# A change to a kernel

A Trainium2 kernel in raw Bass. Each change is traced through the code before it is run; then its result is given, and at the end why.

## The inputs

From the reference program:

~~~python
D_MODEL = 1024
BATCH = 1
SEQ = 128
DEPTH = 2
DEC_BATCH = 1
DEC_SEQ = 512
PAST_LEN = 128
GRID_W = 64
HEAD_DIM = 64
N_Q_HEADS = 8
N_KV_HEADS = 2
Q_PER_KV = N_Q_HEADS // N_KV_HEADS
ATTN_W = N_Q_HEADS * HEAD_DIM
KV_W = N_KV_HEADS * HEAD_DIM
WINDOW = 128
BLOCK = 128
ATTN_SCALE = 0.125
ROPE_THETA = 10000.0
NEG = -1e30
RWKV_HEADS = 4
RWKV_W = RWKV_HEADS * HEAD_DIM
DECAY_RANK = 64
ICLR_RANK = 64
GATE_RANK = 128
SHIFT_WIDTH = 3
DECAY_SCALE = 0.6065306597126334
GN_EPS = 64e-5
RWKV_IN_W = 3 * RWKV_W + GATE_RANK + 2 * DECAY_RANK + 2 * ICLR_RANK
RWKV_SPLITS = (RWKV_W, 2 * RWKV_W, 3 * RWKV_W, 3 * RWKV_W + GATE_RANK,
               3 * RWKV_W + GATE_RANK + 2 * DECAY_RANK)
FNET_GROUPS = 4
FNET_W = FNET_GROUPS * HEAD_DIM
MIX_W = ATTN_W + RWKV_W + FNET_W
IN_W = ATTN_W + 2 * KV_W + RWKV_IN_W + FNET_W
IN_SPLITS = (ATTN_W, ATTN_W + KV_W, ATTN_W + 2 * KV_W, ATTN_W + 2 * KV_W + RWKV_IN_W)
D_FF = -(-8 * D_MODEL // (3 * 256)) * 256
RMS_EPS = 1e-6
~~~

The reference program's inputs, by name, type and shape:

~~~text
x_prompt: float32 [1, 128, 1024]
x_sample: float32 [1, 512, 1024]
cache_k: float32 [1, 2, 128, 2, 64]
cache_v: float32 [1, 2, 128, 2, 64]
state_rwkv: float32 [1, 2, 2, 4, 64, 64]
c: float32 [1, 1024]
c_ctx: float32 [1024]
w_ada: float32 [2, 1024, 6144]
b_ada: float32 [2, 6144]
norm_mix_g: float32 [2, 1024]
norm_ffn_g: float32 [2, 1024]
w_in: float32 [2, 1024, 2176]
w_out: float32 [2, 1024, 1024]
attn_sink: float32 [2, 8]
rwkv_shift_w: float32 [2, 3, 1152]
rwkv_w0: float32 [2, 2, 256]
rwkv_w_up: float32 [2, 2, 64, 256]
rwkv_a0: float32 [2, 2, 256]
rwkv_a_up: float32 [2, 2, 64, 256]
rwkv_g_up: float32 [2, 128, 256]
rwkv_k_k: float32 [2, 256]
rwkv_k_a: float32 [2, 256]
rwkv_r_k: float32 [2, 4, 64]
rwkv_ln_g: float32 [2, 256]
rwkv_ln_b: float32 [2, 256]
ffn_w_in: float32 [2, 1024, 5632]
ffn_w_out: float32 [2, 2816, 1024]
norm_final_g: float32 [1024]
~~~

## The kernel

This version passes the check below. Parts that the changes do not touch are left out, as marked.

~~~python
import math
import numpy as np
import concourse.bass as bass
from concourse import mybir
from contextlib import ExitStack
D = 1024
NC_ = 128
NL = 512
T = NL + NC_
DEPTH = 2
KT = D // 128
DFF = 2816
# ... lines 13 to 176 left out
    def __init__(self, sem, per_layer, primed=0):
        self.sem, self.per, self.made, self.primed = sem, per_layer, 0, primed
# ... lines 179 to 181 left out
    def upto(self, l, n):
        assert l * self.per + n + self.primed > 0
        return l * self.per + n + self.primed
# ... lines 185 to 190 left out
        self.eng, self.sem, self.n = eng, sem, 0
# ... lines 192 to 195 left out
def build(nc, I, O):
# ... lines 197 to 201 left out
    MUL, ADD, SUB, MAX = ALU.mult, ALU.add, ALU.subtract, ALU.max
    ctx = ExitStack()
    with ctx:
# ... lines 205 to 211 left out
        def sem(name):
            return ctx.enter_context(nc.semaphore(name))
# ... lines 214 to 218 left out
        with ExitStack() as states:
            MN, *St = [states.enter_context(nc.sbuf_tensor(n_, s_, f32)) for n_, s_ in (
# ... lines 221 to 234 left out
        cvec = sb("cvec", [128, 16])
# ... lines 236 to 252 left out
        with ExitStack() as small:
            kcT, ckv, kvout, s0in, BN1 = [small.enter_context(nc.sbuf_tensor(n_, s_, f32)) for n_, s_ in (
# ... lines 255 to 337 left out
        sq = ush[:, 4:6, :]
# ... lines 339 to 351 left out
        ps = [PS[:, i, :] for i in range(8)]
# ... lines 353 to 380 left out
        sq_ready = sig("sq_ready", 2 * KT)
        sq_used = sig("sq_used", 2 * (KT - 1))
# ... lines 383 to 405 left out
        s_ps, s_sb = sig("s_ps", NATT), sig("s_sb", 2 * NATT)
        nsink_ready = sig("nsink_ready", 1)
        p_exp = sig("p_exp", 2 * NATT)
        den_diag = sig("den_diag", NATT)
        pt_ps, pt_sb = sig("pt_ps", 2 * NATT), sig("pt_sb", 2 * NATT)
        pv_done = sig("pv_done", NATT)
        o_sb = sig("o_sb", NATT)
        mn_zero = sem("mn_zero")
        ctx_zero = sig("ctx_zero", 1)
        n2 = NPAIR
        s0_ps = sig("s0_ps", 4, primed=1)
        s0_sb = sig("s0_sb", 4)
        tok_ps, tok_sb = sig("tok_ps", n2), sig("tok_sb", n2)
        prod_ps, lp_sb, diag_sb, t0_sb = (sig(x_, n2) for x_ in ("prod_ps", "lp_sb", "diag_sb", "t0_sb"))
        xy_ps, xy_sb = sig("xy_ps", 6 * n2), sig("xy_sb", 6 * n2)
        p1_ps, p1_sb = sig("p1_ps", 5 * n2), sig("p1_sb", 5 * n2)
        ug_ps, ug_sb = sig("ug_ps", n2), sig("ug_sb", n2)
        qmn_ps, qmn_sb = sig("qmn_ps", n2), sig("qmn_sb", n2)
        nstep = sum(1 for g in GROUPS for s in chain_steps(g) if needs_state(s[5], s[2]))
        st_ps, st_sb = sig("st_ps", nstep), sig("st_sb", nstep)
        y_ps, y_sb = sig("y_ps", n2), sig("y_sb", n2)
        fin_ps, fin_sb, fin_st = sig("fin_ps", 1), sig("fin_sb", 1), sig("fin_st", 128)
        ysq_ready = sig("ysq_ready", 2)
        nsum_ready = sig("nsum_ready", 2)
        root_done = sig("root_done", 2)
        rms_inv = sig("rms_inv", 2)
        var_inv = sig("var_inv", 2)
        ft_done = sig("ft_done", 2)
        hid_sig = sig("hid_sig", NPLAIN)
        h_full = sig("h_full", KT)
        t_sum, t_high, t_split = sig("t_sum", 4), sig("t_high", 4), sig("t_split", 4)
        s_sum = sig("s_sum", 4 * NFAST)
        bh_ready, bl_ready = sig("bh_ready", 7 * NFAST), sig("bl_ready", 7 * NFAST)
        sp_done = sig("sp_done", 7 * NFAST)
        ps_copied = sig("ps_copied", 3 * NFAST)
        ps_taken = sig("ps_taken", 4 * NFAST)
# ... lines 442 to 448 stand in the diff
        def acc_item(name):
            i = ITEM_AT[name]
            return i, ps[i % 2], ps[2 + i % 2]
        def post_item(name):
            i = POST_AT[name]
            return i, ps[4 + 2 * (i % 2)], ps[5 + 2 * (i % 2)]
        def post_taken(e, l, name):
            i = POST_AT[name]
            e.wait_ge(post_free[i % 2].sem, post_free[i % 2].upto(l, i // 2 + 1))
        def taken(e, l, name):
            i = ITEM_AT[name]
            e.wait_ge(acc_free[i % 2].sem, acc_free[i % 2].upto(l, i // 2 + 1))
        def layer_before(e, l):
            for f in acc_free:
                e.wait_ge(f.sem, f.upto(l, 0))
        def unit_weights(l, u):
            _, ck, g, nk = UNITS[u]
            raw_w = chunk_at((l,) + ck)[:, 0:2 * nk * 128].rearrange("p (k c) -> p k c", k=nk)
            if u < 2:
                flat = h_lo[:, 4 * u:4 * u + 4, :].rearrange("p k t -> p (k t)")
                parts = [flat[:, nk * 128 * i:nk * 128 * (i + 1)].rearrange("p (k c) -> p k c", k=nk) for i in range(2)]
            elif u == NPROJ:
                parts = [rows_[:, 0:2, :].rearrange("p a t -> p (a t)")[:, 0:nk * 128].rearrange("p (k c) -> p k c", k=nk)
                         for rows_ in (row_lo[:, 13:15, :], in_lo[:, 4:6, :])]
            else:
                if u < NPROJ:
                    flat = (win0, win1)[u % 2].rearrange("p i c -> p (i c)")
                elif u == FFN0 + 2:
                    flat = wsplit
                elif u < FFN0 + 2 * NPLAIN:
                    flat = UNIT_AT[u % 2]
                else:
                    flat = F2_AT[(u - FFN0 - 2 * NPLAIN) % KT % 3]
                parts = [flat[:, nk * 128 * i:nk * 128 * (i + 1)].rearrange("p (k c) -> p k c", k=nk) for i in range(2)]
            return (l,) + ck, raw_w[:, :, 128 * g:128 * g + 128], parts[0], parts[1]
        def fast_slot(si, q):
# ... lines 485 to 501 left out
        def fast_in(q):
            first, second, left, right = slice(0, 4), slice(4, 8), slice(0, TH), slice(TH, T)
# ... lines 504 to 509 left out
        def params(e, l):
            e.wait_ge(par_ready.sem, par_ready.upto(l, 0))
            def prm(at, n, src):
                e.dma_start(prow[at:at + n, :], src.rearrange("(a p) -> a p", p=128)).then_inc(ld_prow[l], 16)
            prm(PR_ADA, 48, I["b_ada"][l])
            prm(PR_NMIX, 8, I["norm_mix_g"][l])
            prm(PR_NFFN, 8, I["norm_ffn_g"][l])
            for j in range(3):
                prm(PR_SHIFT + 9 * j, 9, I["rwkv_shift_w"][l, j])
            for d in range(2):
                prm(PR_W0 + 2 * d, 2, I["rwkv_w0"][l, d])
                prm(PR_A0 + 2 * d, 2, I["rwkv_a0"][l, d])
            prm(PR_KK, 2, I["rwkv_k_k"][l])
            prm(PR_KA, 2, I["rwkv_k_a"][l])
            prm(PR_RK, 2, I["rwkv_r_k"][l].rearrange("h d -> (h d)"))
            prm(PR_LNG, 2, I["rwkv_ln_g"][l])
            prm(PR_LNB, 2, I["rwkv_ln_b"][l])
        block = ctx.enter_context(nc.Block())
        @block.sync
        def _(e):
# ... lines 530 to 556 left out
            for n, (l, kind, i) in enumerate(CHUNKS):
# ... lines 558 to 564 left out
                if (kind, i) == ("f1", 0) and l + 1 < DEPTH:
                    params(e, l + 1)
# ... lines 567 to 577 left out
                def src(w, c0, n_):
                    return w[l, :, c0:c0 + n_].rearrange("(k p) c -> p k c", p=128)
# ... lines 580 to 583 left out
                    w_ = 256 if i < 4 else 128
                    e.dma_start(dst[:, :, 0:w_], src(I["w_in"], 768 + 256 * i, w_)).then_inc(done, 16)
                elif kind == "q":
                    for j in range(2):
                        for g in range(2):
                            e.dma_start(dst[:, :, 128 * j + 64 * g:128 * j + 64 * g + 64],
                                        src(I["w_in"], 128 * i + 64 * j + 256 * g, 64)).then_inc(done, 16)
                elif kind in ("k", "v", "fn"):
                    c0 = {"k": 512, "v": 640, "fn": 1920 + 128 * i}[kind]
                    e.dma_start(dst[:, :, 0:128], src(I["w_in"], c0, 128)).then_inc(done, 16)
                elif kind == "wo":
                    wo = I["w_out"]
                    c0 = 256 * i
                    for g in range(2):
                        e.dma_start(dst[64 * g:64 * g + 64, 0:4, :],
                                    wo[l, 256 * g:256 * g + 256, c0:c0 + 256].rearrange(
                                        "(k p) c -> p k c", p=64)).then_inc(done, 16)
                    e.dma_start(dst[:, 4:8, :], wo[l, 512:1024, c0:c0 + 256].rearrange(
                        "(k p) c -> p k c", p=128)).then_inc(done, 16)
                elif kind == "f1":
                    for g in range(2):
                        e.dma_start(dst[:, :, 128 * g:128 * g + 128],
                                    src(I["ffn_w_in"], DFF * g + 128 * i, 128)).then_inc(done, 16)
                else:
                    a, b = PARTS[i // 4]
                    c0 = 256 * (i % 4)
                    e.dma_start(ring[:, sl, 0:(b - a) * 256].rearrange("p (k c) -> p k c", k=b - a),
                                I["ffn_w_out"][l, 128 * a:128 * b, c0:c0 + 256].rearrange(
                                    "(k p) c -> p k c", p=128)).then_inc(done, 16)
            e.wait_ge(sp_done.sem, sp_done.upto(DEPTH - 1, 7 * NFAST))
            e.dma_start(grow, I["norm_final_g"].partition_broadcast(128)).then_inc(ld_grow, 16)
            for t in range(5):
                e.wait_ge(y_act if t % 2 else y_dve, t // 2 + 1)
                dst = O["y_s"][0, 128 * t:128 * t + 128, :] if t < 4 else O["y_p"][0]
                e.dma_start(dst, xo[:, t, :]).then_inc(y_stored, 16)
            e.wait_ge(y_stored, 80)
# ... lines 620 to 631 stand in the diff
                def weight_low(u):
                    _, raw_w, hi, lo = unit_weights(l, u)
                    e.wait_ge(wh_ready.sem, wh_ready.upto(l, u + 1))
                    nc.gpsimd.tensor_tensor(lo, raw_w, hi, SUB).then_inc(wl_ready(), 1)
                weight_low(0)
                weight_low(1)
                if l == 0:
                    e.dma_start(masks[:, :, :], I["t_masks"]).then_inc(ld_tab, 16)
                    e.dma_start(lvl[:, :, :, :], I["t_lvl"]).then_inc(ld_tab, 16)
                    e.dma_start(attmask[:, :], I["t_attmask"]).then_inc(ld_tab, 16)
                    e.dma_start(reset[:, :], I["t_reset"]).then_inc(ld_tab, 16)
                layer_before(e, l)
                nc.gpsimd.memset(raw[:, :, 0:1], 0.0)
                nc.gpsimd.memset(raw[:, :, 513:514], 0.0)
                nc.gpsimd.memset(raw[:, :, 642:643], 0.0).then_inc(pads_zero(), 1)
                for u in range(2, UNIT_OF[("q", 2)]):
                    weight_low(u)
                e.wait_ge(ld_rope.sem, ld_rope.upto(l, 16))
                for r in range(5):
                    weight_low(UNIT_OF[("q", 2)] + r)
                    dst = qt[:, r, 0:NL] if r < 4 else kt[:, 0:NL]
                    e.wait_ge(rot_raw.sem, rot_raw.upto(l, r + 1))
                    nc.gpsimd.tensor_tensor(dst, raw[:, r % 2, 0:NL], rope[:, 0, :], MUL).then_inc(rot_cos(), 1)
                weight_low(NPROJ - 1)
                taken(e, l, ("kvT", 0))
                e.dma_start(O["new_k"][0, l].rearrange("s h d -> s (h d)"), kvout[:, :]).then_inc(kv_stored(16), 16)
                e.dma_start(O["new_v"][0, l].rearrange("s h d -> s (h d)"), vtok[:, 512:640]).then_inc(kv_stored(16), 16)
                e.wait_ge(conv_out.sem, conv_out.upto(l, 9))
                e.wait_ge(acc_ready.sem, acc_ready.upto(l, ITEM_AT[("w", 0, 0)] + 1))
                for t in range(2):
                    nc.gpsimd.tensor_scalar(rate[t], ush[:, 2 + t, :], par[:, PR_KK + t:PR_KK + t + 1], None,
                                            MUL).then_inc(kk_raw(), 1)
                for t in range(2):
                    own.after(nc.gpsimd.tensor_tensor(bon[t], ush[:, t, :], ush[:, 2 + t, :], MUL))
                    nc.gpsimd.tensor_scalar(bon[t], bon[t], par[:, PR_RK + t:PR_RK + t + 1], None,
                                            MUL).then_inc(rk_prod(), 1)
# ... lines 668 to 687 left out
                state_in(0)
                by_r_and_rate(0)
                unit_diagonals(0)
                state_in(1)
                for g in range(1, 4):
                    unit_diagonals(g)
                e.wait_ge(fin_sb.sem, fin_sb.upto(l, 1))
                for t in range(2):
                    for d in range(2):
                        for g in range(2):
                            e.dma_start(O["new_s"][0, l, d, 2 * t + g],
                                        stout[:, t, d, 64 * g:64 * g + 64]).then_inc(fin_st(16), 16)
                unit_diagonals(4)
                def add_squares(la, which, k):
                    e.wait_ge(sq_ready.sem, sq_ready.upto(la, which * KT + k + 1))
                    nc.gpsimd.tensor_tensor(sq[:, 1, :], sq[:, 1, :], sq[:, 0, :], ADD).then_inc(sq_pair(), 1)
                for u in range(NPROJ, FFN0):
                    weight_low(u)
                    k = u - NPROJ - 2
                    if k in PAIR_ENDS:
                        add_squares(l, 1, k)
                e.wait_ge(fin_st.sem, fin_st.upto(l, 128))
                e.wait_ge(kv_stored.sem, kv_stored.upto(l, 32))
                for u in range(FFN0, NUNIT):
                    weight_low(u)
                    k = u - (NUNIT - KT) - 2
                    if k in PAIR_ENDS:
                        add_squares(l + 1, 0, k)
        @block.tensor
        def _(e):
            mm = nc.tensor.matmul
            tr = nc.tensor.transpose
            e.wait_ge(ld_const, 16 * 3)
            tr(ps[6][:, 0:16], crow, ident[0:16, 0:16]).then_inc(xT_ps, 1)
            for t in range(5):
                e.wait_ge(ld_x[t], 16)
# ... lines 724 to 730 stand in the diff
                    last.then_inc(xT_ps, 1)
            e.wait_ge(c_ready, 3)
            def quarters(out, w, k, n, v):
                for c in range(4):
                    last = mm(out[32 * c:32 * c + 32, 0:QW], w, v[:, QW * c:QW * c + QW], start=(k == 0), stop=(k == n - 1))
                return last
            def spread(lat, cx, v):
                for at, n, c in ((0, QW, 0), (QW, QW, 1), (2 * QW, QW, 2), (3 * QW, NL - 3 * QW, 3), (NL, NC_, 3)):
                    w = mats[:, 5 + c, :]
                    out = cx[:, at - NL:at - NL + n] if at >= NL else lat[:, at:at + n]
                    last = mm(out, w, v[:, at - QW * c:at - QW * c + n], start=True, stop=True)
                return last
            for l in range(DEPTH):
                def begin(name):
                    i, lat, cx = acc_item(name)
                    e.wait_ge(acc_free[i % 2].sem, acc_free[i % 2].upto(l, i // 2))
                    return lat, cx
                def chunk(name, of=None):
                    key = (l if of is None else of,) + name
                    landed(e, key)
                    return chunk_at(key)
                def both(lat, cx, w, k, n, v):
# ... lines 753 to 759 stand in the diff
                def pair_part(which, k):
                    if k < KT - 2 and k not in PAIR_ENDS:
                        return
                    la = l if which else l + 1
                    if k in PAIR_ENDS:
                        e.wait_ge(sq_pair.sem, sq_pair.upto(l, (0 if which else 3) + k // 2 + 1))
                        quarters(ps[5], onesD[:, 0:32], k - 1, KT, sq[:, 1, :]).then_inc(sq_used(2), 2)
                    else:
                        norm_part(la, which, k)
                def last_part(k):
                    if k in PAIR_ENDS:
                        e.wait_ge(sq_pair.sem, sq_pair.upto(l, 3 + k // 2 + 1))
                    else:
                        e.wait_ge(sq_ready.sem, sq_ready.upto(DEPTH, k + 1))
                    if k in PAIR_ENDS or k >= KT - 2:
                        for at, c0, step in ((0, 0, 128), (128, NL, 0)):
                            for c in range(4):
                                last = mm(ps[5][32 * c:32 * c + 32, at:at + 128], onesD[:, 0:32],
                                          sq[:, k % 2, c0 + step * c:c0 + step * c + 128],
                                          start=(k == 1 and at == 0), stop=(k == KT - 1), skip_group_check=True)
                        last.then_inc((sq_used if k < KT - 1 else nsum_ready).sem, 2 if k in PAIR_ENDS else 1)
                    if k >= 1:
                        e.wait_ge(xo_sb, k)
                    for t in range(5):
                        out = ps[4 + 2 * (k % 2)][:, 128 * t:128 * t + 128] if t < 4 else ps[7][:, 0:128]
                        last = tr(out, x[:, k, 128 * t:128 * t + 128], ident)
                    last.then_inc(xo_ps, 1)
                def warm(n):
                    for _ in range(n):
                        mm(ps[6][:, 0:256], ident, mats[:, 0:2, :], start=True, stop=True)
                def inverse(which):
                    lat, cx = begin(("inv", which))
                    if l == 0 and which == 0:
                        lat, cx = FIRST_INV
                    e.wait_ge(rms_inv.sem, rms_inv.upto(l, which + 1))
                    spread(lat, cx, rot[:, 0:QW]).then_inc(acc_ready(), 1)
                def ada_rows(j, la):
                    if j >= 2:
                        e.wait_ge(mrow_sb.sem, mrow_sb.upto(la, j - 1))
                    bank = ps[6 + j % 2]
                    w = [chunk(("ada", 2 * j + i), la)[:, 0:2048].rearrange("p (k c) -> p k c", k=KT) for i in range(2)]
# ... lines 801 to 806 left out
                def ada_cols(j, la):
                    e.wait_ge(mrow_sb.sem, mrow_sb.upto(la, j + 1))
                    bank, at = (ps[4], 8 * ADA_BLOCK[j]) if j < 4 else (ps[5], 8 * j)
                    last = mm(bank[:, at:at + 8], mrow[:, :],
                              ident.rearrange("p (g s) -> p g s", g=4)[:, :, 0:2], start=True, stop=True)
                    last.then_inc(mcol_ps(), 1)
# ... lines 813 to 840 left out
                        last.then_inc(acc_ready(), 1)
                def first_two(u):
                    on_high = [(k, p) for k in range(KT) for p in (0, 1)]
                    on_low = [(k, 2) for k in range(KT)]
                    unit(u, on_high, 3 * KT)
                    unit(u + 1, on_high, 3 * KT)
                    unit(u, on_low, 3 * KT, len(on_high))
                    unit(u + 1, on_low, 3 * KT, len(on_high))
                def whole(u):
                    nk = UNITS[u][3]
                    unit(u, [(k, p) for k in range(nk) for p in range(3)], 3 * nk)
                def product(si, q):
                    n, w_hi, w_lo = fast_slot(si, q)
                    v_hi, v_lo, _ = fast_in(q)
                    bank = ps[5] if q in (A12, S1_, S4_) else ps[6 + si % 2]
                    e.wait_ge(bl_ready.sem, bl_ready.upto(l, 7 * si + q + 1))
                    if si == 0 and q in T_AT:
                        e.wait_ge(t_split.sem, t_split.upto(l, T_AT[q] + 1))
                    if q == A11 and si >= 2:
                        e.wait_ge(ps_taken.sem, ps_taken.upto(l, 4 * (si - 1)))
                    if q == A12 and si >= 1:
                        e.wait_ge(ps_taken.sem, ps_taken.upto(l, 4 * (si - 1) + 3))
                    if q in (S2_, S3_, S4_):
                        e.wait_ge(ps_copied.sem, ps_copied.upto(l, 3 * si + {S2_: 1, S3_: 2, S4_: 3}[q]))
                    if q in (S1_, A22):
                        e.wait_ge(ps_taken.sem, ps_taken.upto(l, 4 * si + {S1_: 1, A22: 2}[q]))
                    for k in range(4):
                        for p in range(3):
                            last = mm(bank[:, 0:TH], (w_lo if p == 1 else w_hi)[:, k, :],
                                      (v_lo if p == 2 else v_hi)[:, k, :],
                                      start=(q in (A11, A12, S1_) and k == 0 and p == 0),
                                      stop=(k == 3 and p == 2), skip_group_check=True)
                    last.then_inc(sp_done(), 1)
                def small():
                    e.wait_ge(ld_prow[l], 16 * 15)
                    lat, cx = begin(("small", 0))
# ... lines 877 to 889 stand in the diff
                    warm(8)
                else:
                    small()
                def swap(r):
                    if r >= 2:
                        e.wait_ge(swap_read.sem, swap_read.upto(l, r - 1))
                    e.wait_ge(rot_raw.sem, rot_raw.upto(l, r + 1))
                    mm(ps[6 + r % 2][:, :], swapm, raw[:, r % 2, 0:NL], start=True, stop=True).then_inc(swap_ps(), 1)
                if l > 0:
                    warm(4)
                if l > 0:
                    inverse(0)
                warm(4)
                if l > 0:
                    first_two(0)
                else:
                    for k0 in (0, KT // 2):
                        on_high = [(k, p) for k in range(k0, k0 + KT // 2) for p in (0, 1)]
                        on_low = [(k, 2) for k in range(k0, k0 + KT // 2)]
                        unit(0, on_high, 3 * KT, 3 * k0)
                        unit(1, on_high, 3 * KT, 3 * k0)
                        if k0 == 0:
                            ada_rows(2, l)
                            ada_rows(3, l)
                            e.wait_ge(h_scaled.sem, h_scaled.upto(l, KT // 2))
                            ada_cols(2, l)
                        unit(0, on_low, 3 * KT, 3 * k0 + KT)
                        if k0 == 0:
                            ada_cols(3, l)
                        unit(1, on_low, 3 * KT, 3 * k0 + KT)
                ada_rows(4, l)
                for m in range(2, 9):
                    whole(UNIT_OF[("rw", m)])
                    if m % 2 == 0:
                        ada_cols(3 + m // 2, l)
                    if m % 2 == 1:
# ... lines 926 to 998 left out
                ada_cols(8, l)
# ... lines 1000 to 1005 left out
                ada_cols(9, l)
# ... lines 1007 to 1009 left out
                ada_cols(10, l)
                ada_rows(11, l)
                lora_rows("a", 1)
                ada_cols(11, l)
                def attention(first, last_pair, items_before):
                    for q_ in range(2):
                        e.wait_ge(acc_free[q_].sem, acc_free[q_].upto(l, (items_before + 1 - q_) // 2))
                    def scores(m):
# ... lines 1018 to 1021 left out
                        for kind, t, nt in key_runs(b):
                            w = 128 * nt
                            for g in range(2):
                                r = slice(64 * g, 64 * g + 64)
# ... lines 1026 to 1071 left out
                rows_of = (slice(0, 64), slice(64, 128))
# ... lines 1073 to 1076 left out
                def recurrence(first, last_group, items_before, pairs_before):
                    for q_ in range(2):
                        e.wait_ge(acc_free[q_].sem, acc_free[q_].upto(l, (items_before + 1 - q_) // 2))
                    e.wait_ge(o_sb.sem, o_sb.upto(l, pairs_before))
                    halves = [(hd, ck, rows_of[ck], rows_of[1 - ck]) for hd in range(2) for ck in range(2)]
                    def products(g, n):
# ... lines 1083 to 1085 left out
                        tiles = [(hd, rows_of[hd], rows_of[ck], rows_of[1 - ck],
                                  slice(128 * t + 64 * ck, 128 * t + 64 * ck + 64)) for ck in range(2) for hd in range(2)]
# ... lines 1088 to 1095 left out
                    def token_tiles(g, n):
# ... lines 1097 to 1102 left out
                        c = slice(128 * t, 128 * t + 128)
# ... lines 1104 to 1118 left out
                    for g in range(first, last_group):
# ... lines 1120 to 1173 left out
                        for n, (p, ht, d, t) in enumerate(group):
                            e.wait_ge(ug_sb.sem, ug_sb.upto(l, base + n + 1))
                            quads = [(rows_of[hd], hd, ps[2 * p + ck], rows_of[ck], slice(64 * hd, 64 * hd + 64))
# ... lines 1177 to 1260 left out
                for m in range(2, KT):
                    unit(NPROJ + m, early + late, 3 * KT)
                    pair_part(1, m - 2)
                    if ahead and m == 3:
                        ada_cols(0, ahead)
                        ada_rows(1, ahead)
                    if ahead and m == 5:
                        ada_cols(1, ahead)
                        ada_rows(2, ahead)
                pair_part(1, KT - 2)
                if ahead:
                    ada_cols(2, ahead)
                    ada_rows(3, ahead)
                else:
                    warm(4)
                pair_part(1, KT - 1)
                warm(3)
                inverse(1)
                warm(4)
                first_two(FFN0)
                if ahead:
                    ada_cols(3, ahead)
                for u in range(FFN0 + 2, FFN0 + 2 * NPLAIN):
                    whole(u)
                for part in range(len(PARTS)):
                    for si in fast_pairs(part):
                        for q in range(7):
                            product(si, q)
                    for m in range(KT):
                        whole(UNIT_OF[("f2", m, part)])
                        if part == len(PARTS) - 1 and m > 0:
                            if ahead:
                                pair_part(0, m - 1)
                            else:
                                last_part(m - 1)
                if ahead:
                    warm(4)
                    pair_part(0, KT - 1)
                else:
                    last_part(KT - 1)
            e.wait_ge(root_done.sem, root_done.upto(DEPTH, 1))
            mm(ps[5][:, 256:260], rot[:, 0:128], mats[:, 5:9, 0], start=True, stop=True)
            mm(ps[5][:, 260:261], rot[:, 128:256], mats[:, 5, 0:1], start=True, stop=True).then_inc(rcol_ps, 1)
# ... lines 1304 to 1320 stand in the diff
                act(sq[:, k % 2, :], x[:, k, :], ACT.Square).then_inc(sq_ready() if l < DEPTH else sq_ready.sem, 1)
            def load_root_table():
                act(root_table[:, :], eps[:, 0:1], ACT.Sqrt)
            def norm_root(l, which):
                e.wait_ge(nsum_ready.sem, nsum_ready.upto(l, which + 1))
                act(rot[:, 0:QW], ps[5][:, 0:QW], ACT.Sqrt, bias=eps[:, 0:1]).then_inc(
                    root_done(), 1)
            def norm_shift(l, which):
                dst = h_hi if which else in_hi
                for k in range(KT):
                    e.wait_ge(h_scaled.sem, h_scaled.upto(l, which * KT + k + 1))
                    for s, (a, b) in enumerate(STREAMS):
# ... lines 1333 to 1339 stand in the diff
                    e.wait_ge(acc_ready.sem, acc_ready.upto(l, i + 1))
# ... lines 1341 to 1348 stand in the diff
                    act(par[:, :], lat[:, 0:NPR], ACT.Copy).then_inc(free(), 1)
                    taken(e, l, ("small", 0))
                    act(omka[:, :], par[:, PR_KA:PR_KA + 2], ACT.Copy, scale=-1.0, bias=1.0).then_inc(par_ready(), 1)
                def weight_high(u, of=None):
                    name = UNITS[u][0]
                    if name[0] == "f2":
                        _, m, part = name
                        if m == 0:
                            e.wait_ge(bl_ready.sem, bl_ready.upto(l, 7 * fast_pairs(part)[-1] + S4_ + 1))
                        elif m < 3:
                            e.wait_ge(sp_done.sem, sp_done.upto(l, 7 * (fast_pairs(part)[-1] + 1)))
                        else:
                            e.wait_ge(acc_ready.sem, acc_ready.upto(l, ITEM_AT[("f2", m - 3, part)] + 1))
                    elif u >= 2 and u != FFN0 + 2:
                        e.wait_ge(acc_ready.sem, acc_ready.upto(l, ITEM_AT[UNITS[u - 2][0]] + 1))
                    key, raw_w, hi, lo = unit_weights(l if of is None else of, u)
                    landed(e, key)
                    act(hi, raw_w, ACT.Copy).then_inc(wh_ready(), 1)
                if l == 0:
                    weight_high(0)
                    weight_high(1)
                norm_shift(l, 0)
                e.wait_ge(pads_zero.sem, pads_zero.upto(l, 1))
                def ada_rows(j, la):
                    e.wait_ge(ada_done.sem, ada_done.upto(la, 2 * j + 2))
                    e.wait_ge(mcol_ps.sem, mcol_ps.upto(la, j))
                    act(mrow[:, :], ps[6 + j % 2][:, 0:128], ACT.Copy).then_inc(mrow_sb(), 1)
                for m in range(9):
                    weight_high(m + 2)
                    free, lat, cx = ready(("rw", m))
                    if m >= 2:
                        e.wait_ge(conv_out.sem, conv_out.upto(l, m - 1))
                    act(raw[:, m % 2, 1:TH + 1], lat[:, 0:TH], ACT.Copy)
                    act(raw[:, m % 2, TH + 1:NL + 1], cx[:, 0:NL - TH], ACT.Copy)
                    act(raw[:, m % 2, NL + 2:T + 2], cx[:, NL - TH:TH], ACT.Copy)
                    w1 = par[:, PR_SHIFT + 9 + m:PR_SHIFT + 10 + m]
# ... lines 1385 to 1459 left out
                for t in range(2):
                    e.wait_ge(kk_raw.sem, kk_raw.upto(l, t + 1))
                    act(rate_sq[t], rate[t], ACT.Square).then_inc(kk_sq(), 1)
# ... lines 1463 to 1566 left out
                for t in range(2):
                    post_taken(e, l, ("mean", t))
                    act(e01[:, t, :], ush[:, 2 + t, :], ACT.Square).then_inc(ysq_ready(), 1)
# ... lines 1570 to 1579 left out
                for k in range(KT):
# ... lines 1581 to 1585 left out
                    norm_square(l, 1, k)
# ... lines 1587 to 1658 left out
                for part in range(len(PARTS)):
# ... lines 1660 to 1674 left out
                        e.wait_ge(hid_split.sem, hid_split.upto(l, NPLAIN + si))
                        product_copy(si, S2_, E2, own_x)
                        block_ahead(si, S2_, 5)
                        product_copy(si, S1_, G5[:, :], ps[5])
                        block_ahead(si, S1_, 5)
                        if ends:
                            weight_high(f2)
                        block_ahead(si, S3_, 5)
                        block_ahead(si, S4_, 5)
                        left_or_right_silu(si, 3, E2)
                        block_ahead(si, A22, 5)
                    pair_high(si, tile)
                    weight_high(f2 + 1)
                    if final:
                        load_root_table()
                    for m in range(KT):
                        if m + 2 < KT:
                            weight_high(f2 + m + 2)
                        elif final and ahead:
                            weight_high(m + 2 - KT, ahead)
                        if final:
                            taken(e, l, ("f2", m, part))
                            norm_square(l + 1, 0, m)
                    if not final:
                        for n in range(5):
                            block_high(FAST[part + 1], n)
            e.wait_ge(nsum_ready.sem, nsum_ready.upto(DEPTH, 1))
            act(rot[:, 0:256], ps[5][:, 0:256], ACT.Sqrt, bias=eps[:, 0:1]).then_inc(root_done.sem, 1)
            e.wait_ge(rcol_sb, 1)
            e.wait_ge(xo_sb, KT)
            for t in (1, 3):
                act(xo[:, t, :], xo[:, t, :], ACT.Copy, scale=rcol[:, t:t + 1]).then_inc(y_act, 1)
        @block.vector
        def _(e):
            own = Own(e, dve_own)
            V = nc.vector
# ... lines 1711 to 1721 stand in the diff
                g = par[:, (PR_NMIX, PR_NFFN)[which]:(PR_NMIX, PR_NFFN)[which] + 8][:, k].unsqueeze(2).to_broadcast(
                    [128, k.stop - k.start, 2])
                V.scalar_tensor_tensor(gain[:, which, k, :], mod[:, n + k.start:n + k.stop, :], 1.0, g,
                                       ADD, MUL).then_inc(gain_ready(), 1)
                e.wait_ge(gain_ready.sem, gain_ready.upto(l, 3 if which else part + 1))
            def mod_half(l, part):
                e.wait_ge(mcol_ps.sem, mcol_ps.upto(l, 2 * part + 2))
                for at in (4 * part, 8 + 4 * part):
                    own.after(V.tensor_tensor(mod[:, at:at + 4, :],
                                              ps[4][:, 2 * at:2 * at + 8].rearrange("p (m s) -> p m s", s=2),
                                              par[:, PR_ADA + at:PR_ADA + at + 4].unsqueeze(2).to_broadcast([128, 4, 2]),
                                              ADD))
                gains(l, 0, part)
            def norm_inverse(l, which):
                e.wait_ge(root_done.sem, root_done.upto(l, which + 1))
                V.reciprocal(rot[:, 0:QW], rot[:, 0:QW]).then_inc(rms_inv(), 1)
            def norm_scale(l, which, tiles, low=True):
                i, lat, cx = acc_item(("inv", which))
                e.wait_ge(acc_ready.sem, acc_ready.upto(l, i + 1))
                first = l == 0 and which == 0
                if first:
                    lat, cx = FIRST_INV
                for k in tiles:
                    for s, (a, b) in enumerate(STREAMS):
                        last = V.scalar_tensor_tensor(h[:, k, a:b], x[:, k, a:b], gain[:, which, k, s:s + 1],
                                                      (lat[:, :], cx[:, 0:NC_])[s], MUL, MUL)
                    last.then_inc(h_scaled(), 1)
                if tiles[-1] == KT - 1:
                    e.wait_ge(h_scaled.sem, h_scaled.upto(l, which * KT + KT))
                    if not first:
                        e.sem_inc(acc_free[i % 2](), 1)
                if low:
                    for k in tiles:
                        low_part(l, which, k)
            def low_part(l, which, k):
                hi, lo = (h_hi, h_lo) if which else (in_hi, in_lo)
                e.wait_ge(h_ready.sem, h_ready.upto(l, which * KT + k + 1))
                for s, (a, b) in enumerate(STREAMS):
# ... lines 1760 to 1766 stand in the diff
                    e.wait_ge(acc_ready.sem, acc_ready.upto(l, i + 1))
                    return acc_free[i % 2], lat, cx
                layer_before(e, l)
                def row_copy(j):
                    e.wait_ge(ada_done.sem, ada_done.upto(l, 2 * j + 2))
                    if j >= 1:
                        e.wait_ge(mcol_ps.sem, mcol_ps.upto(l, j))
                    V.tensor_copy(mrow[:, :], ps[6 + j % 2][:, 0:128]).then_inc(mrow_sb(), 1)
                if l == 0:
                    row_copy(0)
                    free, lat, cx = ready(("small", 0))
                    V.tensor_copy(par[:, :], lat[:, 0:NPR]).then_inc(free(), 1)
                    taken(e, l, ("small", 0))
                    V.tensor_scalar(omka[:, :], par[:, PR_KA:PR_KA + 2], -1.0, 1.0, MUL, ADD).then_inc(par_ready(), 1)
                    norm_inverse(l, 0)
                    row_copy(1)
                    e.wait_ge(par_ready.sem, par_ready.upto(l, 1))
                    mod_half(l, 0)
                    e.wait_ge(acc_ready.sem, acc_ready.upto(l, ITEM_AT[("inv", 0)] + 1))
                    e.sem_inc(acc_free[ITEM_AT[("inv", 0)] % 2](), 1)
                    norm_scale(l, 0, range(KT // 2))
                    row_copy(2)
                    row_copy(3)
                    mod_half(l, 1)
                    norm_scale(l, 0, range(KT // 2, KT))
                else:
                    norm_inverse(l, 0)
                    e.wait_ge(par_ready.sem, par_ready.upto(l, 1))
                    mod_half(l, 0)
                    mod_half(l, 1)
                    norm_scale(l, 0, range(KT))
                for m in range(9):
                    taken(e, l, ("rw", m))
                    wl = par[:, PR_SHIFT + m:PR_SHIFT + m + 1]
                    wr = par[:, PR_SHIFT + 18 + m:PR_SHIFT + 19 + m]
                    r_ = raw[:, m % 2, :]
# ... lines 1803 to 1958 left out
                def recurrence(first, last_group):
                    for g in range(first, last_group):
# ... lines 1961 to 2007 left out
                        for n, (p, ht, d, t) in enumerate(group):
                            e.wait_ge(qmn_ps.sem, qmn_ps.upto(l, base + n + 1))
                            c = slice(128 * t, 128 * t + 128)
# ... lines 2011 to 2021 left out
                        for i, (p, ht, d, t, hf, ck) in enumerate(steps):
# ... lines 2023 to 2035 left out
                            c = slice(128 * t, 128 * t + 128)
# ... lines 2037 to 2082 left out
                def turned(k):
                    e.wait_ge(ld_grow, 16)
                    e.wait_ge(xo_ps, k + 1)
                    c = slice(128 * k, 128 * k + 128)
# ... lines 2087 to 2101 left out
                def plain_gate(i):
                    free, lat, cx = ready(("gate", i))
                    e.wait_ge(hid_sig.sem, hid_sig.upto(l, i + 1))
                    e.sem_inc(free(), 1)
# ... lines 2106 to 2227 left out
def tables():
# ... lines 2229 to 2264 left out
    for g in range(2):
        o = slice(HD * g, HD * g + HD)
# ... lines 2267 to 2302 left out
~~~

## The check

Each version is built for the chip and then run in the instruction-level simulator with its race detector on. The run must end, and the outputs must be finite and agree with the reference within bounds. A version can fail by a data race, a semaphore race, a deadlock, NaN or inf, wrong values, a read of memory that it has not written, or a refusal by the build. The simulator fills memory that was never written with NaN and refuses most reads of bytes that still belong to an earlier tile. The race detector takes semaphore waits and drains, with what follows from them, as order. Queue order serves between TensorE's matmuls and transposes, except in the row-tile case below; on another engine it does not order a compute instruction's write after an earlier compute instruction's read, whatever the distance. It also counts as data races, when nothing orders them, two engines on one PSUM bank and 32-partition quadrant, reads included; two matmuls from different row tiles of one tiling mode into one bank and quadrant; and two Pool instructions in which different Q7 cores both read or both write the same 16 partitions, the cores being counted from each operand's start partition. A wait on an engine's compute instruction covers its earlier compute instructions. Most reads of SBUF or PSUM bytes last written under another tensor's name are refused, padding included.

## Change 1, to the kernel above

~~~diff
--- before.py
+++ after.py
@@ -442,7 +442,8 @@
         g_sig = sig("g_sig", 2 * NFAST)
         right_ready = sig("right_ready", NFAST)
         hid_high = sig("hid_high", NFAST)
-        xT_ps, xT_sb, c_ready = sem("xT_ps"), sem("xT_sb"), sem("c_ready")
+        xT_ps, c_ready = sem("xT_ps"), sem("c_ready")
+        xT_sb, sq_first = [[sem(f"{n_}{q_}") for q_ in range(2)] for n_ in ("xT_sb", "sq_first")]
         ld_grow, xo_ps, xo_sb, rcol_ps, rcol_sb = (sem(x_) for x_ in ("ld_grow", "xo_ps", "xo_sb", "rcol_ps", "rcol_sb"))
         y_dve, y_act, y_stored = sem("y_dve"), sem("y_act"), sem("y_stored")
         dve_own, pool_own = sem("dve_own"), sem("pool_own")
@@ -620,12 +621,12 @@
         @block.gpsimd
         def _(e):
             own = Own(e, pool_own)
-            params(e, 0)
             nc.gpsimd.memset(eps[:, 0:1], RMS_EPS).then_inc(mn_zero, 1)
             nc.gpsimd.memset(eps[:, 1:2], 1e-12).then_inc(mn_zero, 1)
             nc.gpsimd.memset(eps[:, 2:3], GN_EPS).then_inc(mn_zero, 1)
             nc.gpsimd.memset(ones[:, :], 1.0).then_inc(mn_zero, 1)
             nc.gpsimd.memset(csil[:, :, :], 0.0).then_inc(mn_zero, 1)
+            params(e, 0)
             e.wait_ge(mn_zero, 5)
             e.wait_ge(xT_ps, 11)
             for l in range(DEPTH):
@@ -724,7 +725,7 @@
                 for g in range(2):
                     n = 2 * t + g
                     if n >= 2:
-                        e.wait_ge(xT_sb, n - 1)
+                        e.wait_ge(xT_sb[g], t)
                     for k in range(4):
                         last = tr(ps[4 + n % 2][:, 128 * k:128 * k + 128],
                                   xin[:, t, 512 * g + 128 * k:512 * g + 128 * k + 128], ident)
@@ -753,7 +754,10 @@
                     mm(lat[:, :], w, v[:, 0:NL], start=(k == 0), stop=(k == n - 1))
                     return mm(cx[:, 0:NC_], w, v[:, NL:T], start=(k == 0), stop=(k == n - 1))
                 def norm_part(la, which, k):
-                    e.wait_ge(sq_ready.sem, sq_ready.upto(la, which * KT + k + 1))
+                    if la == 0 and which == 0:
+                        e.wait_ge(sq_first[k % 2], k // 2 + 1)
+                    else:
+                        e.wait_ge(sq_ready.sem, sq_ready.upto(la, which * KT + k + 1))
                     done = sq_used if k < KT - 1 else nsum_ready
                     quarters(ps[5], onesD[:, 0:32], k, KT, sq[:, k % 2, :]).then_inc(
                         done(), 1)
@@ -877,13 +881,13 @@
                     tr(lat[:, 0:NPR], prow[:, :], ident[0:NPR, 0:NPR]).then_inc(acc_ready(), 1)
                 if l == 0:
                     ada_rows(0, l)
-                    e.wait_ge(xT_sb, 10)
+                    e.wait_ge(xT_sb[0], 5)
+                    e.wait_ge(xT_sb[1], 5)
                     for k in range(KT):
                         norm_part(0, 0, k)
-                        if k == 1:
-                            ada_cols(0, l)
                         if k == 3:
                             small()
+                    ada_cols(0, l)
                     ada_rows(1, l)
                     inverse(0)
                     ada_cols(1, l)
@@ -1304,17 +1308,13 @@
         @block.scalar
         def _(e):
             act = nc.scalar.activation
-            e.wait_ge(mn_zero, 5)
-            e.wait_ge(xT_ps, 1)
-            act(cvec[:, :], ps[6][:, 0:16], ACT.Copy).then_inc(c_ready, 1)
             e.wait_ge(c_ready, 1)
             act(csil_s[:, :], cvec[:, 0:16], ACT.Sigmoid).then_inc(c_ready, 1)
-            for n in range(10):
-                t, g = n // 2, n % 2
-                e.wait_ge(xT_ps, n + 2)
-                c = slice(128 * t, 128 * t + 128)
-                act(x[:, 4 * g:4 * g + 4, c], ps[4 + n % 2][:, :].rearrange("p (k t) -> p k t", k=4),
-                    ACT.Copy).then_inc(xT_sb, 1)
+            for t in range(5):
+                e.wait_ge(xT_ps, 2 * t + 2)
+                act(x[:, 0:4, 128 * t:128 * t + 128], ps[4][:, :].rearrange("p (k t) -> p k t", k=4),
+                    ACT.Copy).then_inc(xT_sb[0], 1)
+            e.wait_ge(mn_zero, 5)
             def norm_square(l, which, k):
                 if k >= 2:
                     e.wait_ge(sq_used.sem, sq_used.upto(l, which * (KT - 1) + k - 1))
@@ -1333,7 +1333,8 @@
                         last = act(dst[:, k, a:b], h[:, k, a:b], ACT.Identity,
                                    bias=mod[:, 24 * which + k, s:s + 1])
                     last.then_inc(h_ready(), 1)
-            e.wait_ge(xT_sb, 10)
+            for q_ in range(2):
+                e.wait_ge(xT_sb[q_], 5)
             for l in range(DEPTH):
                 def ready(name):
                     i, lat, cx = acc_item(name)
@@ -1341,8 +1342,10 @@
                     return acc_free[i % 2], lat, cx
                 layer_before(e, l)
                 if l == 0:
-                    for k in range(KT):
-                        norm_square(0, 0, k)
+                    for k in range(0, KT, 2):
+                        if k >= 2:
+                            e.wait_ge(sq_used.sem, sq_used.upto(0, k - 1))
+                        act(sq[:, 0, :], x[:, k, :], ACT.Square).then_inc(sq_first[0], 1)
                 norm_root(l, 0)
                 if l > 0:
                     free, lat, cx = ready(("small", 0))
@@ -1711,11 +1714,17 @@
             for s in signals.values():
                 if s.primed:
                     e.sem_inc(s.sem, s.primed)
+            e.wait_ge(xT_ps, 1)
+            V.tensor_copy(cvec[:, :], ps[6][:, 0:16]).then_inc(c_ready, 1)
+            e.wait_ge(mn_zero, 5)
             e.wait_ge(c_ready, 2)
-            e.wait_ge(mn_zero, 5)
             V.tensor_tensor(csil[:, :, 0:2].rearrange("p k s -> p s k"), cvec[:, 0:16].rearrange("p (s k) -> p s k", s=2),
                             csil_s.rearrange("p (s k) -> p s k", s=2), MUL).then_inc(c_ready, 1)
             V.tensor_tensor(eye64[:, :], ident[:, 0:64], ident[:, 64:128], ADD)
+            for t in range(5):
+                e.wait_ge(xT_ps, 2 * t + 3)
+                V.tensor_copy(x[:, 4:8, 128 * t:128 * t + 128],
+                              ps[5][:, :].rearrange("p (k t) -> p k t", k=4)).then_inc(xT_sb[1], 1)
             def gains(l, which, part=0):
                 k = slice(0, KT) if which else slice(4 * part, 4 * part + 4)
                 n = 24 * which + 8
@@ -1760,7 +1769,13 @@
                     last = V.scalar_tensor_tensor(lo[:, k, a:b], h[:, k, a:b], mod[:, 24 * which + k, s:s + 1],
                                                   hi[:, k, a:b], ADD, SUB)
                 last.then_inc(hl_ready(), 1)
-            e.wait_ge(xT_sb, 10)
+            for q_ in range(2):
+                e.wait_ge(xT_sb[q_], 5)
+            for k in range(1, KT, 2):
+                if k >= 2:
+                    e.wait_ge(sq_used.sem, sq_used.upto(0, k - 1))
+                V.tensor_tensor(sq[:, 1, :], x[:, k, :], x[:, k, :], MUL).then_inc(sq_first[1], 1)
+            e.sem_inc(sq_ready(KT), KT)
             for l in range(DEPTH):
                 def ready(name):
                     i, lat, cx = acc_item(name)
~~~

### Trace

1. Hunks in order.
 - Semaphores: `xT_sb` becomes a pair; a new pair `sq_first` appears; three more semaphores in all.
 - Pool: `params(e, 0)` moves behind the five memsets that raise `mn_zero`.
 - PE transposes: the wait becomes `xT_sb[g] >= t`; banks ps[4], ps[5].
 - `norm_part`: for layer 0, which 0 it waits on `sq_first[k % 2]`.
 - PE start: waits on both `xT_sb`; `ada_cols(0, l)` moves from k == 1 to behind the loop.
 - Scalar: loses the cvec copy; copies ps[4] only; the `mn_zero` wait moves later; squares even k only.
 - Vector: takes the cvec copy, the ps[5] copies and the odd squares, then `e.sem_inc(sq_ready(KT), KT)`.

2. Condition vector. PE's first transpose raises `xT_ps` to 1. Vector waits for 1, copies `ps[6][:, 0:16]` to `cvec`, `c_ready` = 1. Scalar waits for 1, runs Sigmoid, `c_ready` = 2. Vector waits for 2, multiplies, `c_ready` = 3. Could two increments meet one wait? Each increment stands behind a wait on the one before, so no. Vector's read of its own `cvec` is covered, since 2 can only follow 1. PE next writes ps[6] in `ada_rows(0, l)`, behind `e.wait_ge(c_ready, 3)`. PSUM read by VectorE is allowed, and the shapes are both [128, 16].

3. Removed early `mn_zero` wait on Scalar. Which Scalar instruction needs eps? The first is `norm_root`, with `bias=eps[:, 0:1]`; the new wait stands before it. The Sigmoid and the ps[4] copies take nothing from eps, ones or csil. Vector writes `csil` over the memset only after its own `e.wait_ge(mn_zero, 5)`. Covered.

4. Pool order. The memsets now run with nothing ahead of them. `params` waits for `par_ready.upto(0, 0)`, which Vector primes in its opening loop, before any of its own waits. The memset targets have no earlier writer in the printed lines, and moving them earlier releases Vector sooner. `small()` still waits for `16 * 15` on `ld_prow`.

5. Transposes, n = 2t + g. Values of `xT_ps`: 1 after crow, then n + 2. Scalar at t = 0 waits 2 (n = 0, ps[4]); at t = 2 waits 6 (n = 4); at t = 4 waits 10 (n = 8). Vector waits 3, 7, 11 for n = 1, 5, 9 in ps[5]. PE, n = 2: waits `xT_sb[0] >= 1`, so Scalar's read of tile 0 is done. n = 3: `xT_sb[1] >= 1`. n = 9: `xT_sb[1] >= 4`. Each bank is refilled only after its one reader. Scalar and Vector read different banks, so the Trainium skill's rule in "PSUM — Partial Sum Buffer", that two engines must not touch one bank and quadrant together, is kept.

6. Can that start deadlock? PE at n = 3 needs Vector's first copy, which needs `c_ready` 2 (Scalar, needing only Vector's copy) and `mn_zero` 5 (Pool, needing nothing). PE asks for `c_ready` 3 only after the transposes, and nothing before that asks for more of PE than `xT_ps`. There is no cycle.

7. Reads of x. Scalar writes x[:, 0:4], Vector x[:, 4:8]. Scalar squares k = 0, 2, 4, 6, half of which Vector wrote; Vector squares 1 and 3, which Scalar wrote. Both wait for both semaphores at 5 first, their own included. This also matters on one engine: "VectorE: DVE Perf Modes" says the DRAIN does not make a same-engine read-after-write safe. The waits on `xT_sb[0]` and `xT_sb[1]` supply the order.

8. Squares. Scalar k = 0 raises `sq_first[0]` to 1; Vector k = 1 raises `sq_first[1]` to 1. PE k = 0 waits [0] >= 1, reads slot 0, `sq_used` = 1; k = 1 waits [1] >= 1, `sq_used` = 2. Scalar k = 2 waits `sq_used` >= 1, slot 0 free; Vector k = 3 waits >= 2, slot 1 free. Middle: k = 5 waits 4, meaning part 3 is done. Last: Scalar k = 6 waits 5, Vector k = 7 waits 6; PE k = 7 waits `sq_first[1] >= 4` and raises `nsum_ready`. Seven `sq_used` increments match `KT - 1`. Each slot's rewrite is ordered behind its read and, through it, behind the earlier write.

9. Does Vector's loop now block something PE needs in between? PE in `norm_part` 0 to 7 needs only the squares, and `small()` at k = 3 needs the parameter DMAs and the primed `acc_free`. `ada_cols(0)` needs `mrow_sb` 1, from `row_copy(0)`, which Vector reaches only after k = 7. At the old place, k == 1, PE would have stopped with Vector waiting for `sq_used` 2; the move behind the loop removes that. Then Vector: `row_copy(0)`, small copy, `norm_inverse`, `row_copy(1)`. PE: `ada_cols(0)`, `ada_rows(1)`, `inverse(0)` (waits `rms_inv`), `ada_cols(1)` (waits `mrow_sb` 2). `row_copy(1)` waits `mcol_ps` 1 from `ada_cols(0)`. The orders agree.

10. Banks after the move. `ada_cols(0)` writes ps[4] while Scalar's `norm_root` may read ps[5]: different banks. PE waited for both `xT_sb` at 5, so ps[4] and ps[5] have no copy reader left.

11. `e.sem_inc(sq_ready(KT), KT)`. This is a sequencer increment, and "PSUM — Partial Sum Buffer" warns that such an increment is no completion signal. Does a wait take it as one? Layer 0's first half now waits on `sq_first`, raised by the squares themselves. The first printed `sq_ready` waits are `which * KT + k + 1` with which = 1, k = 1, so 10, then up to 16: these need Scalar's increments on top of the 8. Can Scalar's increments run unordered with the 8? Scalar's second-half squares come after `h_scaled` and `acc_ready` results that depend on Vector instructions later than the `sem_inc`, so the 8 is ordered ahead. The total stays 8 + 8 for layer 0, matching `2 * KT`. A count argument is already used in `fin_st(16)` and `sq_used(2)`.

12. Later Scalar writes of sq[:, 1, :]: Scalar passed `nsum_ready` 1, which follows PE's k = 7 read and thus Vector's last write. The new operands are fp32 SBUF views and PSUM reads on VectorE, which are legal. Lines left out could name `xT_sb` or make the semaphore total tight; the printed lines show neither.

13. Weighing. No fault was found. The riskiest new access is Vector's write of `sq[:, 1, :]` beside PE's reads, closed by `e.wait_ge(sq_used.sem, sq_used.upto(0, k - 1))` and `e.wait_ge(sq_first[k % 2], k // 2 + 1)`; next is the bulk increment of `sq_ready`, closed in step 11. The version is expected to pass.

Verdict before the run: it passes the check (chance of passing: 87 in 100).

### Result

The version passed the check. It also gave the right result on a Trainium2 chip.

## Why change 1 passed

A near version deadlocked:

~~~text
DeadlockException: Deadlock detected!
simulate(): machine quiescent with 56 timeline(s) still parked — deadlock:
  core 0 I-1081: parked on SemWait { wait: SyncWait { sync_type: semaphore, id: 141, ant_name: Some("mrow_sb"), wait_mode: sem_ge_imm, wait_value: Some(1), wait_reg: None }, receive_overhead_ns: 29 }
  core 0 I-18203: parked on SemWait { wait: SyncWait { sync_type: semaphore, id: 135, ant_name: Some("sq_used"), wait_mode: sem_ge_imm, wait_value: Some(3), wait_reg: None }, receive_overhead_ns: 8 }
[cut]
~~~

From that version to this one:

~~~diff
--- before.py
+++ after.py
@@ -886,8 +886,7 @@
                     for k in range(KT):
                         norm_part(0, 0, k)
-                        if k == 1:
-                            ada_cols(0, l)
                         if k == 3:
                             small()
+                    ada_cols(0, l)
                     ada_rows(1, l)
                     inverse(0)
~~~

PE consumes the first squares in `norm_part(0, 0, k)`, and Vector now makes the odd ones before it reaches `row_copy(0)`, the copy that raises `mrow_sb` to 1. A PE wait for that copy closes a cycle if it stands before part 5, which raises `sq_used` to the 6 that Vector's k = 7 needs.

This version has none: `ada_cols(0, l)`, which opens with `e.wait_ge(mrow_sb.sem, mrow_sb.upto(la, j + 1))`, stands after the loop over k.

The near version called it at `if k == 1:`, and its message matches. I-1081, parked on `mrow_sb` at 1, is likely that PE wait. By then parts 0 and 1 had raised `sq_used` to 2. I-18203, parked on `sq_used` at 3, is likely Scalar at k = 4. Vector passes k = 3 (needs 2) and stops at k = 5 (needs 4); that wait is not among the printed lines of the message. So PE waits for Vector, and Vector for PE's next parts.

In the kernel before the change the early call was safe because Scalar made all eight squares, so Vector could reach `row_copy(0)` meanwhile.

The rule comes from the code's waits and from the message. On memory, `sq_first` pairs each square with its reader, and `sq_used.upto(0, k - 1)` holds each rewrite of a `sq` slot.

The trace in hindsight. The forecast was right. Step 9 decided it: `row_copy(0)` comes only after Vector's k = 7, so `ada_cols(0)` could not stay at k == 1; behind the loop it is safe.

Step 9 is false in one detail, "with Vector waiting for `sq_used` 2". The call stood after `norm_part(0, 0, 1)`, so `sq_used` was already 2. Vector's k = 3 passes and k = 5 waits for 4, while Scalar's k = 4 waits for 3, the value in the message.

Steps 4 and 11 rest partly on left-out lines: whether `signals` holds `par_ready`, and how `sq_ready(KT)` counts. The result settles for the checker that neither stops the run nor races, and the chip run that the outputs were right there.

To carry over. When part of a producer loop moves to another engine, check what that engine does only after the loop, and whether the consumer waits for any of it between the loop's items.
